# A change to a kernel

A Trainium2 kernel in Tile. Each change is traced through the code before it is run; then its result is given, and at the end why.

## The inputs

From the reference program:

~~~python
D_MODEL = 2048
BATCH = 1
SEQ = 256
DEPTH = 1
SSM_HEAD_DIM = 64
SSM_HEADS = D_MODEL // SSM_HEAD_DIM
D_SSM = SSM_HEADS * SSM_HEAD_DIM
SSM_GROUPS = 8
HEADS_PER_GROUP = SSM_HEADS // SSM_GROUPS
D_STATE = 128
CONV_WIDTH = 4
SSD_CHUNK = 128
D_XBC = D_SSM + 2 * SSM_GROUPS * D_STATE
ATT_HEAD_DIM = 128
ATT_HEADS = D_MODEL // ATT_HEAD_DIM
D_ATT = ATT_HEADS * ATT_HEAD_DIM
DILATION_PAIRS = ((128, 1), (512, 4), (2048, 16))
ATT_BLOCK = 128
D_MIX = D_SSM + D_ATT
IN_SPLITS = (D_SSM,
             D_SSM + D_XBC,
             D_SSM + D_XBC + SSM_HEADS,
             D_SSM + D_XBC + SSM_HEADS + D_ATT,
             D_SSM + D_XBC + SSM_HEADS + 2 * D_ATT)
D_IN_PROJ = D_SSM + D_XBC + SSM_HEADS + 3 * D_ATT
D_FF = 4 * D_MODEL
EPS = 1e-6
kernel_name = "hymba_ssd_dilated_swa_sqrelu"
_drawn_inputs = setup_inputs
def setup_inputs(seed: int = 0) -> dict:
    key = jax.random.key(seed)
    ks = jax.random.split(key, 16)
    L = DEPTH
    def gain(k, n):
        return 1.0 + 0.1 * jax.random.normal(k, (L, n), jnp.float32)
    dt0 = jnp.exp(jax.random.uniform(ks[5], (L, SSM_HEADS), jnp.float32,
                                     math.log(1e-3), math.log(1e-1)))
    dt_bias = dt0 + jnp.log(-jnp.expm1(-dt0))
    return {
        "x": jax.random.normal(ks[0], (BATCH, SEQ, D_MODEL), jnp.float32),
        "norm_mix_pre": gain(ks[1], D_MODEL),
        "w_in": jax.random.normal(ks[2], (L, D_MODEL, D_IN_PROJ), jnp.float32) * D_MODEL ** -0.5,
        "conv_w": jax.random.normal(ks[3], (L, CONV_WIDTH, D_XBC), jnp.float32) * CONV_WIDTH ** -0.5,
        "conv_b": 0.01 * jax.random.normal(ks[4], (L, D_XBC), jnp.float32),
        "dt_bias": dt_bias,
        "a_log": jnp.log(jax.random.uniform(ks[6], (L, SSM_HEADS), jnp.float32, 1.0, 16.0)),
        "d_skip": gain(ks[7], SSM_HEADS),
        "ssm_norm_w": gain(ks[8], D_SSM),
        "w_out": jax.random.normal(ks[9], (L, D_MIX, D_MODEL), jnp.float32) * D_MIX ** -0.5,
        "norm_mix_post": gain(ks[10], D_MODEL),
        "norm_mlp_pre": gain(ks[11], D_MODEL),
        "w_up": jax.random.normal(ks[12], (L, D_MODEL, D_FF), jnp.float32) * D_MODEL ** -0.5,
        "w_down": jax.random.normal(ks[13], (L, D_FF, D_MODEL), jnp.float32) * D_FF ** -0.5,
        "norm_mlp_post": gain(ks[14], D_MODEL),
    }
def setup_inputs(seed=0):
    import zlib
    import numpy as np
    out = dict(_drawn_inputs(seed))
    spreads = {}
    factors = {'conv_b': 5.587}
    for name, (base, spread) in spreads.items():
        noise = np.random.default_rng([zlib.crc32(name.encode()), seed]).standard_normal(out[name].shape)
        drawn = base * np.exp(spread * noise) if base else spread * noise
        out[name] = __import__('jax').numpy.asarray(drawn.astype(out[name].dtype))
    for name, factor in factors.items():
        out[name] = (out[name] * factor).astype(out[name].dtype)
    return out
~~~

## The kernel

This version passes the check below. Parts that the changes do not touch are left out, as marked.

~~~python
from collections import deque
from contextlib import ExitStack
import numpy as np
import concourse.bass as bass
import concourse.tile as tile
from concourse import mybir
from concourse._compat import with_exitstack
F32 = mybir.dt.float32
F32R = mybir.dt.float32r
BF16 = mybir.dt.bfloat16
AF = mybir.ActivationFunctionType
ALU = mybir.AluOpType
P = 128
S = 256
D = 2048
NT = S // P
NK = D // P
DSSM = 2048
NG = 8
HPG = 4
HD = 64
NST = 128
NH = 16
DH = 128
DFF = 8192
EPS = 1e-6
COL_Z = 0
COL_X = DSSM
COL_B = COL_X + DSSM
COL_C = COL_B + NG * NST
COL_DT = COL_C + NG * NST
COL_Q = COL_DT + 32
COL_K = COL_Q + NH * DH
COL_V = COL_K + NH * DH
NB = 512
KB = 2
MASKED = -1.0e30
PAIRS = ((128, 1), (512, 4), (2048, 16))
AHEAD = 1_000_000
BUFS = 5
EARLY = 5
LATE = 3
WARM = 6
STAY = 4
EIGHT = 8
FINE = 4
# ... lines 47 to 53 left out
    def ln_count(q, k):
        d = q[:, None] - k[None, :]
        n = sum(((d >= 0) & (d <= w) & (d % r == 0)).astype(np.int64) for w, r in PAIRS)
        return np.where(n > 0, np.log(np.maximum(n, 1)), MASKED)
# ... lines 58 to 61 left out
def hymba_layer(ctx: ExitStack, tc: tile.TileContext, x, norm_mix_pre, w_in, conv_w, conv_b, dt_bias, a_log,
# ... lines 63 to 65 left out
    w_in, w_out, w_up, w_down = w_in[0], w_out[0], w_up[0], w_down[0]
    xt = x[0].rearrange("(t p) d -> p t d", p=P)
    ot = out[0].rearrange("(t p) d -> p t d", p=P)
    cp = ctx.enter_context(tc.tile_pool(name="cp", bufs=1))
    edge = ctx.enter_context(tc.tile_pool(name="edge", bufs=1, side="right"))
    edge.tile([P, 120], F32, name="edge_r")
    wp = ctx.enter_context(tc.tile_pool(name="wp", bufs=1))
    pacc = ctx.enter_context(tc.tile_pool(name="pacc", bufs=6, space=bass.MemoryType.PSUM))
    psm = ctx.enter_context(tc.tile_pool(name="psm", bufs=2, space=bass.MemoryType.PSUM))
    dram = ctx.enter_context(tc.tile_pool(name="dram", bufs=1, space=bass.MemoryType.DRAM))
    qp = ctx.enter_context(tc.tile_pool(name="qp", bufs=NK // 4))
    ma = ctx.enter_context(tc.tile_pool(name="ma", bufs=4))
    us = []
    def quad(shape, dtype=F32R):
        return qp.tile(shape, dtype, name="q", tag="q")
    def oct_(pool, shape, dtype=F32R):
        return pool.tile(shape, dtype, name="m", tag="m")
    def new_u():
        us[:] = [quad([P, 4, 2, S]) for _ in range(NK // 4)]
    def u(k):
        return us[k // 4][:, k % 4]
    new_u()
    mix = [tuple(oct_(ma, [P, EIGHT, S]) for _ in range(2)) for _ in range(2)]
    def part(k):
        return *mix[k // EIGHT], k % EIGHT
    cst = cp.tile([P, consts.shape[1]], F32, name="cst")
# ... lines 92 to 96 left out
    ones = cp.tile([P, P], F32, name="ones")
    half = cp.tile([P, 16], F32, name="half")
    cp.tile([P, 80], F32, name="edge_l")
    def bank():
        return pacc.tile([P, NB], F32, name="acc")
    def psmall():
        return psm.tile([P, NB], F32, name="ps")
    def rsqrt_mean(dst, sums, n):
        m = cp.tile(list(sums.shape), F32, name="rm", bufs=2)
        nc.vector.tensor_scalar(m, sums, 1.0 / n, EPS, op0=ALU.mult, op1=ALU.add)
        nc.gpsimd.tensor_tensor(dst, m, half[:, :sums.shape[1]], op=ALU.pow)
    def split(hi, lo, src, scale=None):
        if scale is None:
            return (nc.scalar.activation(hi, src, AF.Copy),
                    nc.vector.tensor_tensor(lo, src, hi.bitcast(F32), op=ALU.subtract))
        return (nc.scalar.activation(hi, src, AF.Copy, scale=scale),
                nc.vector.scalar_tensor_tensor(lo, src, scale, hi.bitcast(F32), op0=ALU.mult, op1=ALU.subtract))
    def fetch(src, k0, c0, step=KB, into=None):
        raw = wp.tile([P, KB, NB], F32, name="raw", bufs=4) if into is None else into
        for j in range(0, KB, step):
            rs = slice((k0 + j) * P, (k0 + j + step) * P)
            nc.sync.dma_start(raw[:, j:j + step], src[rs, c0:c0 + NB].rearrange("(k p) n -> p k n", p=P))
        return raw
    def parts():
        return [wp.tile([P, KB, NB], F32R, name=n, bufs=BUFS) for n in ("hi", "lo")]
    behind = []
    def weights(src, k0, c0, fetch=fetch):
        with tc.high_priority(offset=AHEAD):
            raw = fetch(src, k0, c0)
            hi, lo = parts()
            with ExitStack() as order:
                while behind:
                    order.enter_context(tc.issue_after(behind.pop().ins))
                split(hi, lo, raw)
        return hi, lo
    waiting = deque()
    def pump(n=1):
        for _ in range(n):
            if waiting:
                work = waiting.popleft()
                if next(work, work) is not work:
                    waiting.append(work)
    def drain():
        while waiting:
            pump()
    def row_tiles(src, c0, ks, acc, acts, first=True, last=True, lag=0, at_end=None, pumps=1, fetch=fetch):
        held = {}
        n = len(ks)
        for i in range(n + lag):
# ... lines 146 to 160 left out
            pump(pumps)
    def gemm_tokens(src, c0, acts, nk, lag=0, at_end=None, pumps=1):
        acc = [bank() for _ in range(NT)]
        row_tiles(src, c0, range(nk // KB), acc, acts, True, True, lag, at_end, pumps)
        return acc
    def features():
        return [bank().rearrange("p (b s) -> p b s", b=2) for _ in range(4)]
    def products(acc, hi, lo, k0, order):
        for f, j in order:
            nc.tensor.matmul(acc[f], hi[:, j, f * P:(f + 1) * P], u(k0 + j), start=k0 + j == 0, stop=False,
                             skip_group_check=True)
        for f, j in order:
            nc.tensor.matmul(acc[f][:, 0], lo[:, j, f * P:(f + 1) * P], u(k0 + j)[:, 0], start=False,
                             stop=k0 + j == NK - 1, skip_group_check=True)
    def gemm_features(src, c0):
        acc = features()
        for k0 in range(0, NK, KB):
            hi, lo = weights(src, k0, c0)
            edges = k0 in (0, NK - KB)
            for fs in [(f,) for f in range(4)] if edges else [range(4)]:
                products(acc, hi, lo, k0, [(f, j) for f in fs for j in range(KB)])
            pump()
        return acc
    def added(dst, acc):
        with tc.high_priority(offset=AHEAD):
            for f, a in enumerate(acc):
                nc.scalar.activation(dst[:, f], a[:, 1], AF.Copy)
                nc.vector.tensor_tensor(dst[:, f], a[:, 0], dst[:, f], op=ALU.add)
    def act_u(k):
        t = us[k // 4]
        return t[:, :, 0], t[:, :, 1], k % 4
    sq1 = cp.tile([P, NT, 4], F32, name="sq1")
    rstd = cp.tile([P, NT], F32, name="rstd")
    par = cp.tile([P, P], F32, name="par")
    cw = cp.tile([P, 4, 32], F32, name="cw")
    bias_b = cp.tile([P, 32], F32, name="bias_b")
    a_b = cp.tile([P, 32], F32, name="a_b")
    skip_b = cp.tile([P, 32], F32, name="skip_b")
# ... lines 199 to 202 left out
    xp = xp_.enter_context(tc.tile_pool(name="xp", bufs=1, side="right", reuse_waits="tile"))
    xs0 = xp.tile([P, NT, D], F32, name="xs0")
    pre = xp.tile([16, P], F32, name="pre")
    rows = xp.tile([64, P], F32, name="rows")
    crow = xp.tile([P, P], F32, name="crow")
    def warm(n):
        p = psmall()
        for _ in range(n):
            nc.tensor.matmul(p[:, 0:P], ones, ones, start=True, stop=True)
    def load_x(k0):
        cs = slice(k0 * P, (k0 + KB) * P)
        nc.sync.dma_start(xs0[:, :, cs], xt[:, :, cs])
    def load_parameters():
        for r, src in enumerate((norm_mlp_pre, ssm_norm_w)):
            nc.sync.dma_start(rows[16 * r:16 * r + 16], src[0].rearrange("(k p) -> k p", p=P))
        nc.sync.dma_start(rows[32:64], conv_b[0].rearrange("(k p) -> k p", p=P))
        nc.sync.dma_start(crow, conv_w[0].rearrange("w (k p) -> (w k) p", p=P))
        nc.sync.dma_start(cst[:, P:], consts[:, P:])
        for dst, src in ((bias_b, dt_bias), (a_b, a_log), (skip_b, d_skip)):
            nc.sync.dma_start(dst, src[0].partition_broadcast(P))
    def turn_parameters():
        q = psmall()
        nc.tensor.transpose(q[:, 0:64], rows, ident[0:64, 0:64])
        nc.tensor.transpose(q[:, P:2 * P], crow, ident)
        nc.vector.tensor_copy(par[:, 16:80], q[:, 0:64])
        nc.vector.tensor_copy(cw.rearrange("p a b -> p (a b)"), q[:, P:2 * P])
    spare = [bank() for _ in range(2)]
    def turn_x(k0):
        q = [psmall() for _ in range(KB)] if k0 % (2 * KB) else spare
        for f in range(KB):
            for t in range(NT):
                ks = slice((k0 + f) * P, (k0 + f + 1) * P)
                nc.tensor.transpose(q[f][:, t * P:(t + 1) * P], xs0[:, t, ks], ident)
        return q
    def split_x(k0, q, f):
        return split(u(k0 + f)[:, 0], u(k0 + f)[:, 1], q[f][:, :S], w_pre[:, k0 + f:k0 + f + 1])
    def squares(i):
        c, t = divmod(i, NT)
        junk = xp.tile([P, NB], BF16, name="junk", bufs=2)
        nc.scalar.activation(junk, xs0[:, t, c * NB:(c + 1) * NB], AF.Square, accum_out=sq1[:, t, c:c + 1])
    def first_block():
        acc = features()
        raws = {}
        def load(k0):
            raws[k0] = fetch(w_in, k0, COL_B, step=1 if k0 < FINE else KB)
        def part(k0, hi, lo, js):
            split(hi[:, js], lo[:, js], raws[k0][:, js])
# ... lines 250 to 286 left out
    with tc.high_priority(offset=2 * AHEAD), tc.manual_schedule():
# ... lines 288 to 295 left out
    sq = cp.tile([P, NT], F32, name="sq")
    nc.vector.tensor_reduce(sq, sq1, axis=mybir.AxisListType.X, op=ALU.add)
    rsqrt_mean(rstd, sq, D)
    def over_partitions(dst, col):
        p = psmall()
        for t in range(NT):
            dg = cp.tile([P, P], F32, name="dg", bufs=2)
            nc.vector.tensor_scalar(dg, ident, col[:, t:t + 1], None, op0=ALU.mult)
            nc.tensor.matmul(p[:, t * P:(t + 1) * P], ones, dg, start=True, stop=True)
        nc.vector.tensor_copy(dst, p[:, :S])
    rbc = cp.tile([P, S], F32, name="rbc")
    over_partitions(rbc, rstd)
    rbq = cp.tile([P, S], F32, name="rbq")
    nc.vector.tensor_scalar(rbq, rbc, DH ** -0.5, None, op0=ALU.mult)
    mid = ExitStack()
    mp = mid.enter_context(tc.tile_pool(name="mp", bufs=1))
    ssd = ExitStack()
    sp1 = ssd.enter_context(tc.tile_pool(name="sp1", bufs=1, side="right", reuse_waits="tile"))
    dt = cp.tile([P, NT, 32], F32, name="dt")
    dA = cp.tile([P, NT, 32], F32, name="dA")
    acs = cp.tile([P, NT, 32], F32, name="acs")
    eacs = cp.tile([P, 32], F32, name="eacs")
    toend = cp.tile([P, 32], F32, name="toend")
    acs_d = dram.tile([32, S], F32, name="acs_d")
    def steps():
        raw = sp1.tile([P, NK, 32], F32, name="raw_dt")
        nc.scalar.dma_start(raw, w_in[:, COL_DT:COL_DT + 32].rearrange("(k p) n -> p k n", p=P))
        wdt = sp1.tile([P, NK, 64], F32R, name="wdt")
        split(wdt[:, :, 0:32], wdt[:, :, 32:64], raw)
        yield
        yield
        acc = psmall()
        for k in range(NK):
            nc.tensor.matmul(acc[:64, :S], wdt[:, k], u(k)[:, 0], start=k == 0, stop=False)
            nc.tensor.matmul(acc[:64, :S], wdt[:, k], u(k)[:, 1], start=False, stop=k == NK - 1)
        both = sp1.tile([64, S], F32, name="both")
        nc.vector.tensor_copy(both, acc[:64, :S])
        yield
        p = psmall()
        for t in range(NT):
            nc.tensor.matmul(p[:, t * 32:(t + 1) * 32], both[:, t * P:(t + 1) * P], two[:64], start=True, stop=True)
        y = sp1.tile([P, NT, 32], F32, name="dt_y")
        for t in range(NT):
            nc.vector.scalar_tensor_tensor(y[:, t], p[:, t * 32:(t + 1) * 32], rstd[:, t:t + 1], bias_b,
                                           op0=ALU.mult, op1=ALU.add)
        e = sp1.tile([P, NT, 32], F32, name="dt_e")
        nc.vector.scalar_tensor_tensor(e, y, -1.0, y, op0=ALU.mult, op1=ALU.min)
        nc.scalar.activation(e, e, AF.Exp)
        r = sp1.tile([P, NT, 32], F32, name="dt_r")
        nc.vector.tensor_scalar(r, e, 2.0, None, op0=ALU.add)
        nc.vector.reciprocal(r, r)
        s = sp1.tile([P, NT, 32], F32, name="dt_s")
        nc.vector.tensor_mul(s, e, r)
        q = sp1.tile([P, NT, 32], F32, name="dt_q")
        nc.vector.tensor_mul(q, s, s)
        h = sp1.tile([P, NT, 32], F32, name="dt_h")
# ... lines 352 to 356 left out
        ea = sp1.tile([P, 32], F32, name="dt_a")
# ... lines 358 to 364 left out
        for t in range(NT):
            nc.tensor.matmul(p[:, t * 32:(t + 1) * 32], triu, dA[:, t], start=True, stop=True)
        nc.tensor.matmul(p[:, 64:96], ones, dA[:, 0], start=True, stop=True)
        nc.vector.tensor_copy(acs.rearrange("p t h -> p (t h)"), p[:, 0:64])
        nc.scalar.activation(eacs, acs[:, 1], AF.Exp)
# ... lines 370 to 372 left out
        for t in range(NT):
            nc.tensor.matmul(p[:32, t * P:(t + 1) * P], dA[:, t], triu, start=True, stop=True)
        rowed = sp1.tile([32, S], F32, name="rowed")
        nc.vector.tensor_copy(rowed, p[:32, :S])
        nc.scalar.dma_start(acs_d, rowed)
    def conv_block(c0, ft0, acc=None):
        acc = acc or gemm_features(w_in, c0)
        dst = mp.tile([P, 4, S], F32, name="cT", bufs=5)
        for b in range(2):
            added(dst[:, 2 * b:2 * b + 2], acc[2 * b:2 * b + 2])
        for b in range(2):
            pad = sp1.tile([P, 2, S + 3], F32, name="pad", bufs=2)
            nc.gpsimd.memset(pad[:, :, 0:3], 0.0)
            nc.vector.tensor_tensor(pad[:, :, 3:], dst[:, 2 * b:2 * b + 2], rbc[:, None, :].to_broadcast([P, 2, S]),
                                    op=ALU.mult)
            for f in range(2):
                ft = ft0 + 2 * b + f
                d = dst[:, 2 * b + f]
                nc.vector.tensor_scalar(d, pad[:, f, 3:], cw[:, 3, ft:ft + 1], None, op0=ALU.mult)
                for w in (2, 1, 0):
                    nc.vector.scalar_tensor_tensor(d, pad[:, f, w:w + S], cw[:, w, ft:ft + 1], d,
                                                   op0=ALU.mult, op1=ALU.add)
                nc.scalar.activation(d, d, AF.Silu, bias=cb[:, ft:ft + 1])
        return dst
    def gate_block(c0):
        acc = gemm_tokens(w_in, c0, act_u, NK)
        dst = mp.tile([P, NT, NB], F32, name="tk", bufs=3)
        for t in range(NT):
            nc.scalar.activation(dst[:, t], acc[t], AF.Silu, scale=rstd[:, t:t + 1])
        return dst
    def ssd_group(sp, g, bT, cT, xT, z):
        hs = slice(HPG * g, HPG * (g + 1))
        bc = sp.tile([P, HPG, S], F32, name="bc")
        nc.scalar.dma_start(bc, acs_d[hs].partition_broadcast(P))
        p = psmall()
        for c in range(NT):
            cs = slice(c * P, (c + 1) * P)
            nc.tensor.matmul(p[:, cs], bT[:, cs], cT[:, cs], start=True, stop=True)
        nc.tensor.transpose(p[:, S:S + P], bT[:, 0:P], ident)
        cbm = sp.tile([P, NT, P], F32, name="cbm")
        nc.vector.tensor_tensor(cbm, p[:, :S].rearrange("p (c i) -> p c i", c=NT),
                                triu[:, None, :].to_broadcast([P, NT, P]), op=ALU.mult)
        bn = sp.tile([P, P], F32, name="bn")
        nc.vector.tensor_copy(bn, p[:, S:S + P])
# ... lines 417 to 420 left out
        xs = sp.tile([P, NT, HPG, HD], F32, name="xs")
        nc.scalar.activation(xs.rearrange("p c r d -> p c (r d)"), p, AF.Copy)
        xdt = sp.tile([P, NT, HPG, HD], F32, name="xdt")
        for c in range(NT):
            nc.vector.tensor_tensor(xdt[:, c], xs[:, c], dt[:, c, hs, None].to_broadcast([P, HPG, HD]), op=ALU.mult)
        xdd = sp.tile([P, HPG, HD], F32, name="xdd")
        nc.gpsimd.tensor_tensor(xdd, xdt[:, 0], toend[:, hs, None].to_broadcast([P, HPG, HD]), op=ALU.mult)
        for c in range(NT):
            nc.gpsimd.tensor_tensor(xs[:, c], xs[:, c], skip_b[:, hs, None].to_broadcast([P, HPG, HD]), op=ALU.mult)
        yield
        for c in range(NT):
            m = bc[:, :, c * P:(c + 1) * P]
            for r in range(HPG):
                h = HPG * g + r
                nc.vector.tensor_scalar(m[:, r], m[:, r], acs[:, c, h:h + 1], 0.0, op0=ALU.subtract, op1=ALU.min)
            nc.scalar.activation(m, m, AF.Exp)
            nc.vector.tensor_tensor(m, m, cbm[:, c, None, :].to_broadcast([P, HPG, P]), op=ALU.mult)
        p = psmall()
        nc.tensor.matmul(p[:, :S], bn, xdd.rearrange("p r d -> p (r d)"), start=True, stop=True)
        st = sp.tile([P, HPG * HD], F32, name="st")
        nc.vector.tensor_copy(st, p[:, :S])
        yield
        nc.tensor.matmul(p[:, S:], cT[:, P:], st, start=True, stop=True)
        yo = sp.tile([P, HPG, HD], F32, name="yo")
        nc.vector.tensor_tensor(yo, p[:, S:].rearrange("p (r d) -> p r d", r=HPG),
                                eacs[:, hs, None].to_broadcast([P, HPG, HD]), op=ALU.mult)
        nc.gpsimd.tensor_tensor(xs[:, 1], xs[:, 1], yo, op=ALU.add)
        p = psmall().rearrange("p (c r d) -> p c r d", c=NT, r=HPG)
        for c in range(NT):
            for r in range(HPG):
                nc.tensor.matmul(p[:, c, r], bc[:, r, c * P:(c + 1) * P], xdt[:, c, r], start=True, stop=True)
        yg = sp.tile([P, NT, HPG * HD], F32, name="yg")
        nc.vector.tensor_tensor(yg, p.rearrange("p c r d -> p c (r d)"), xs.rearrange("p c r d -> p c (r d)"),
                                op=ALU.add)
        nc.vector.tensor_tensor(yg, yg, z, op=ALU.mult)
        gs = sp.tile([P, NT], F32, name="gs")
        for c in range(NT):
            junk = sp.tile([P, HPG * HD], BF16, name="gj")
            nc.scalar.activation(junk, yg[:, c], AF.Square, accum_out=gs[:, c:c + 1])
        gr = sp.tile([P, NT], F32, name="gr")
# ... lines 461 to 474 left out
    sp = ssd.enter_context(tc.tile_pool(name="sp", bufs=2, side="right", reuse_waits="tile"))
    for hb in range(2):
        bT = conv_block(COL_B + hb * NB, 16 + 4 * hb, first if hb == 0 else None)
        if hb == 0:
            waiting.append(steps())
# ... lines 480 to 487 left out
    def attention(ap, h, qT, kT, v):
        s = psmall()
        nc.tensor.matmul(s[:, 0:P], qT[:, 0:P], kT[:, 0:P], start=True, stop=True)
        nc.tensor.matmul(s[:, P:3 * P], qT[:, P:], kT, start=True, stop=True)
        sm = ap.tile([P, 3 * P], F32, name="sm", bufs=3)
        mx = ap.tile([P, 2], F32, name="mx", bufs=3)
        den = ap.tile([P, 2], F32, name="den", bufs=3)
        spans = ((slice(0, P), m0), (slice(P, 3 * P), m1))
        for t, (cs, mk) in enumerate(spans):
            nc.vector.tensor_tensor_reduce(sm[:, cs], s[:, cs], mk, op0=ALU.add, op1=ALU.min, scale=-1.0,
                                           scalar=3.0e38, accum_out=mx[:, t:t + 1])
            nc.scalar.activation(sm[:, cs], sm[:, cs], AF.Exp, bias=mx[:, t:t + 1], scale=-1.0,
                                 accum_out=den[:, t:t + 1])
        nc.vector.reciprocal(den, den)
        for t, (cs, mk) in enumerate(spans):
            nc.vector.tensor_scalar(sm[:, cs], sm[:, cs], den[:, t:t + 1], None, op0=ALU.mult)
        yield
        p = psmall()
# ... lines 506 to 508 left out
        pT = ap.tile([P, 3 * P], F32, name="pT", bufs=3)
        nc.scalar.activation(pT, p[:, :3 * P], AF.Copy)
        yield
        o = psmall()
        nc.tensor.matmul(o[:, :S], v[:, 0], pT[:, :S], start=True, stop=False)
        nc.tensor.matmul(o[:, P:S], v[:, 1], pT[:, S:], start=False, stop=True)
        h_, l_, i = part(NH + h)
        split(h_[:, i], l_[:, i], o[:, :S])
    def queries(c0, scale):
        acc = gemm_features(w_in, c0)
        dst = mp.tile([P, 4, S], F32, name="cT", bufs=5)
        for b in range(2):
            d = dst[:, 2 * b:2 * b + 2]
            added(d, acc[2 * b:2 * b + 2])
            nc.vector.tensor_tensor(d, d, scale[:, None, :].to_broadcast([P, 2, S]), op=ALU.mult)
        return dst
    for hb in range(4):
        qT = queries(COL_Q + hb * NB, rbq)
        kT = queries(COL_K + hb * NB, rbc)
        if hb == 0:
            drain()
            ssd.close()
            mb = ctx.enter_context(tc.tile_pool(name="mb", bufs=4, side="right", reuse_waits="tile"))
            mix.extend(tuple(oct_(mb, [P, EIGHT, S]) for _ in range(2)) for _ in range(2))
            ap_ = ExitStack()
            ap = ap_.enter_context(tc.tile_pool(name="ap", bufs=2, side="right", reuse_waits="tile"))
        acc = gemm_tokens(w_in, COL_V + hb * NB, act_u, NK)
        v = mp.tile([P, NT, NB], F32, name="tk", bufs=3)
# ... lines 537 to 540 left out
    ssq = cp.tile([P, NT, 4], F32, name="ssq")
    ssh = cp.tile([P, NT, 4], F32, name="ssh")
    rm = cp.tile([P, NT], F32, name="rmix")
    rmlp = cp.tile([P, NT], F32, name="rmlp")
    rff = cp.tile([P, NT], F32, name="rff")
    def columns(n):
        return slice(n * NB, (n + 1) * NB)
    acc = [bank() for _ in range(2 * NT)]
    for k in range(EARLY):
        for b in range(2):
            row_tiles(w_out, b * NB, [k], acc[b::2], part, k == 0, False, pumps=2 if k < 2 else 1)
    assert not waiting
    ap_.close()
    mid.close()
    pp = ctx.enter_context(tc.tile_pool(name="pp", bufs=1, reuse_waits="tile"))
    turns = {"raw": 0, "hl": 0}
    def raw_tile():
        turns["raw"] += 1
        if turns["raw"] % 3:
            return wp.tile([P, KB, NB], F32, name="raw", bufs=4)
        return pp.tile([P, KB, NB], F32, name="raw_p", bufs=2)
    def hl_tiles():
        turns["hl"] += 1
        if turns["hl"] % (BUFS + 1):
            return parts()
        return [pp.tile([P, KB, NB], F32R, name=n) for n in ("hi_p", "lo_p")]
    def strip(dtype=F32):
        return pp.tile([P, NB], dtype, name="uu", tag="uu", bufs=2)
    def quarters(t):
        return t.rearrange("p (i s) -> p i s", s=P)
    class Mix:
        def __init__(self, k):
            self.k = k
        def ready(self):
            pass
        def block(self, j, t):
            h_, l_, r = part(self.k * KB + j)
            return tuple(v[:, r, t * P:(t + 1) * P] for v in (h_, l_))
        def whole(self):
            h_, l_, r = part(self.k * KB)
            return tuple(v[:, r:r + KB].bitcast(F32).rearrange("p j (t s) -> p j t s", t=NT) for v in (h_, l_))
        kept = {}
        room = []
        def two(self):
            return quad([P, 2, 2, 4, P])
        def tile(self):
            if not self.room:
                two = self.two()
                self.room.extend(two[:, i] for i in (1, 0))
            return self.room.pop()
        def source(self):
            a = strip()
            h_, l_ = self.whole()
            nc.vector.tensor_tensor(a.rearrange("p (j t s) -> p j t s", j=KB, t=NT), h_, l_, op=ALU.add)
            return quarters(a)
        def sums(self):
            if self.k not in self.kept:
                a, c = self.source(), quarters(strip())
                nc.vector.tensor_tensor(c[:, 0:2], a[:, 0::3], a[:, 1:2].to_broadcast([P, 2, P]), op=ALU.subtract)
                nc.vector.tensor_tensor(c[:, 2], a[:, 0], c[:, 1], op=ALU.add)
                nc.vector.tensor_tensor(c[:, 3], a[:, 2], c[:, 2], op=ALU.subtract)
                d = self.tile()
                split(d[:, 0], d[:, 1], c)
                self.kept[self.k] = d
            self.d = self.kept[self.k]
        def summed(self, i):
            return self.d[:, 0, i], self.d[:, 1, i]
    class Pre(Mix):
        kept = {}
        room = []
        def block(self, j, t):
            v = u(self.k * KB + j)
            return tuple(v[:, i, t * P:(t + 1) * P] for i in range(2))
        def whole(self):
            r = self.k * KB % 4
            v = us[self.k * KB // 4][:, r:r + KB].bitcast(F32)
            return tuple(v[:, :, i].rearrange("p j (t s) -> p j t s", t=NT) for i in range(2))
        def two(self):
            return oct_(ma, [P, 2, 2, 4, P])
    hid = []
    class Hidden(Mix):
        def raw(self):
            r = self.k * KB % EIGHT
            return hid[self.k * KB // EIGHT][:, r:r + KB]
        split_ = {}
        def ready(self):
            if self.k % 2 == 0 or self.k - 1 not in self.split_:
                v = quad([P, 2, 4, S])
                r = self.k // 2 * 4 % EIGHT
                split(v[:, 0], v[:, 1], hid[self.k // 2 * 4 // EIGHT][:, r:r + 4])
                self.split_[self.k // 2 * 2] = v
            self.v = self.split_[self.k // 2 * 2]
            if self.k % 2:
                del self.split_[self.k - 1]
        def block(self, j, t):
            return tuple(self.v[:, i, self.k % 2 * KB + j, t * P:(t + 1) * P] for i in range(2))
        def source(self):
            return self.raw().rearrange("p j (t s) -> p (j t) s", t=NT)
        room = []
        def sums(self):
            self.kept = {}
            super().sums()
    def aside():
        return [pp.tile([P, 3, NB], F32R, name=n) for n in ("xh", "xl")]
    class Group:
        def __init__(self, src, n, acts, by_seven):
            self.src, self.n, self.acts, self.by_seven = src, n, acts, by_seven
        def fetch(self):
            self.raw = [raw_tile() for _ in range(KB)]
            self.hl = [None, None]
            cs = slice(self.n * NB, (self.n + 2) * NB)
            for j in (1, 0) if self.by_seven else (0, 1):
                k = self.acts.k * KB + j
                nc.sync.dma_start(self.raw[j].rearrange("p b n -> p (b n)"), self.src[k * P:(k + 1) * P, cs])
        def add(self):
            if not self.by_seven:
                return
            self.x = pp.tile([P, 3, NB], F32, name="xr")
            (a0, b0), (a1, b1) = ((r[:, 0], r[:, 1]) for r in self.raw)
            e0, s, t4 = (self.x[:, i] for i in range(3))
            for dst, p, q in ((e0, a0, b0), (s, b0, b1), (b0, e0, b1), (t4, b0, a1)):
                nc.vector.tensor_tensor(dst, p, q, op=ALU.add)
        def part(self, j, tiles):
            self.hl[j] = tiles
            split(*tiles, self.raw[j])
        def divide(self):
            self.acts.ready()
            for j in (1, 0) if self.by_seven else (0, 1):
                if self.hl[j] is None:
                    self.part(j, hl_tiles())
            if self.by_seven:
                self.xhl = aside()
                split(*self.xhl, self.x)
        def plain(self, acc, first=False, last=False, ts=(0, 1), bs=(0, 1)):
            for j in range(KB):
                hi, lo = self.hl[j]
                for t in ts:
                    a_h, a_l = self.acts.block(j, t)
                    for b in bs:
                        a = acc[b + 2 * t]
                        nc.tensor.matmul(a, a_h, hi[:, b], start=first and j == 0, stop=False)
                        nc.tensor.matmul(a, a_h, lo[:, b], start=False, stop=False)
                        nc.tensor.matmul(a, a_l, hi[:, b], start=False, stop=last and j == KB - 1)
        def seven(self, acc, more, first, last):
            block, summed = self.acts.block, self.acts.summed
            (a0, e1), (a1, b1) = ([[v[:, b] for v in hl] for b in range(2)] for hl in self.hl)
            e0, s, t4 = ([v[:, i] for v in self.xhl] for i in range(3))
            for dst, (a_h, a_l), (hi, lo), own in (
                    (acc[0], block(1, 0), a1, False), (acc[1], summed(3), b1, False),
                    (more[0], block(0, 0), a0, True), (more[2], summed(2), e1, True),
                    (more[1], summed(1), e0, True), (more[3], summed(0), s, True), (acc[2], block(1, 1), t4, False)):
                nc.tensor.matmul(dst, a_h, hi, start=own and first, stop=False)
                nc.tensor.matmul(dst, a_h, lo, start=False, stop=False)
                nc.tensor.matmul(dst, a_l, hi, start=False, stop=own and last)
    groups = []
    def plan(src, n, kind, order):
        first = len(groups)
        groups.extend(Group(src, n, kind(abs(k)), by_seven) for k, by_seven in order)
        return range(first, len(groups))
    def order_of(ks, by_seven):
        return [(k, k in by_seven) for k in ks]
    at = {"fetch": 0, "add": 0, "sums": 0, "divide": 0}
    def advance(to, sums=True):
        with tc.high_priority(offset=AHEAD):
            for what, last in (("fetch", to + 2), ("divide", to), ("add", to + 1), ("sums", to + 1)):
                while at[what] <= min(last, len(groups) - 1):
                    g = groups[at[what]]
                    if what == "divide" and at["add"] == at["divide"]:
                        g.add()
                        at["add"] += 1
                    if what == "sums":
                        if g.by_seven:
                            g.acts.sums()
                    else:
                        getattr(g, what)()
                    at[what] += 1
    def run(unit, acc, more, combine=None, hooks={}, to=None, started=False):
        sevens = [i for i in unit if groups[i].by_seven]
        for i in unit[:to]:
            advance(i + 2)
            if i in sevens:
                groups[i].seven(acc, more, i == sevens[0], i == sevens[-1])
            else:
                groups[i].plain(acc, first=i == unit[0] and not started, last=i == unit[-1])
            if sevens and i == sevens[-1]:
                combine(more)
            if i - unit[0] in hooks:
                hooks[i - unit[0]]()
    def combined(r):
        def combine(more):
            u_ = strip()
            nc.scalar.activation(r[0, 0], more[0], AF.Copy)
            nc.vector.tensor_tensor(u_, r[0, 0], more[2], op=ALU.subtract)
            nc.vector.tensor_tensor(r[1, 0], more[3], u_, op=ALU.add)
            nc.vector.tensor_tensor(r[0, 1], more[1], u_, op=ALU.add)
            nc.vector.tensor_tensor(r[1, 1], more[3], r[0, 1], op=ALU.add)
        return combine
    def final(r, acc, t, b):
        nc.vector.tensor_tensor(r[t, b], acc[b + 2 * t], r[t, b], op=ALU.subtract if b else ALU.add)
    def four():
        return {(t, b): pp.tile([P, NB], F32, name="r", bufs=4) for t in range(NT) for b in range(2)}
    def squared(r, acc, t, b, n):
        nc.scalar.activation(acc[b + 2 * t], r, AF.Square, accum_out=ssq[:, t, n:n + 1])
    def weighted(r, n):
        nc.vector.tensor_mul(r, r, wpost[:, n])
    def some_of(t):
        v = cp.tile([P, 1], F32, name="some", bufs=4)
        nc.vector.tensor_scalar(v, ssq[:, t, 0:1], ssq[:, t, 1:2], D * EPS, op0=ALU.add, op1=ALU.add)
        return v
    def scale_of(dst, t, some):
        v = cp.tile([P, 1], F32, name="mean", bufs=2)
        nc.vector.tensor_scalar(v, ssq[:, t, 2:3], some, None, op0=ALU.add)
        m = cp.tile([P, 1], F32, name="mean", bufs=2)
        nc.vector.tensor_scalar(m, ssq[:, t, 3:4], v, 1.0 / D, op0=ALU.add, op1=ALU.mult)
        nc.gpsimd.tensor_tensor(dst[:, t:t + 1], m, half[:, 0:1], op=ALU.pow)
    def load_wpost(pool, src):
        w = oct_(pool, [P, 4, NB], F32)
        nc.gpsimd.dma_start(w.rearrange("p n c -> p (n c)"), src[0].partition_broadcast(P))
        return w
    wo0 = plan(w_out, 0, Mix, order_of(range(EARLY, 16), (6, 9, 12)))
    wo1 = plan(w_out, 2, Mix, order_of((0, 1, 6, 2, 4, 3, 9, 5, 12, 7, 8, 10, 11, 13, 14, 15), (6, 4, 9, 12, 8)))
    up = [plan(w_up, 2 * n, Pre,
               order_of(range(8), ()) if n == 0 else
               order_of((0, 1, 3, 2, 5, 4, 7, 6), (3, 5, 7)) if n < 7 else
               order_of((0, 1, 3, 2, 5, 4, 6, 7), (3, 5))) for n in range(8)]
    down = [plan(w_down, 2 * n, Hidden, order_of(range(32), range(4, 27, 3) if n == 0 else range(3, 25, 3)))
            for n in range(2)]
    region = tc.manual_schedule()
    region.__enter__()
    more = [psmall(), bank(), psmall(), bank()]
    r0 = four()
    def first_end():
        for t in range(NT):
            for b in range(2):
                final(r0, acc, t, b)
                squared(r0[t, b], acc, t, b, b)
        for t in range(NT):
            some[t] = some_of(t)
    some = {}
    run(wo0, acc, more, combined(r0), {len(wo0) - 1: first_end}, started=True)
    acc, more = more, acc
    r1 = {}
    h = []
    def early_loads():
        nonlocal wpost
        wpost = load_wpost(ma, norm_mix_post)
        t4 = oct_(ma, [P, 4, NB], F32)
        r1.update({(t, b): t4[:, 2 * t + b] for t in range(NT) for b in range(2)})
    def load_h(pool, src):
        for t in range(NT):
            h.append(oct_(pool, [P, D], F32))
            nc.gpsimd.dma_start(h[t], src[:, t])
    def first_weighted():
        for t in range(NT):
            for b in range(2):
                weighted(r0[t, b], b)
    wpost = None
    run(wo1, acc, more, combined(r1),
        {5: early_loads, 8: lambda: load_h(ma, xt), 9: first_weighted}, to=-LATE)
    late = wo1[-LATE:]
    hd = dram.tile([P, NT, D], F32, name="hd")
    new_u()
    def sum_up(t, n):
        r = (r0, r1)[n // 2][t, n % 2]
        nc.vector.scalar_tensor_tensor(h[t][:, columns(n)], r, rm[:, t:t + 1], h[t][:, columns(n)],
                                       op0=ALU.mult, op1=ALU.add)
    def turn(t, n):
        for f in range(4):
            k = 4 * n + f
            nc.tensor.transpose(more[n][:, f * P:(f + 1) * P], h[t][:, k * P:(k + 1) * P], ident)
    def split_turned(t, n):
        v = quarters(strip())
        for f in range(4):
            k = 4 * n + f
            nc.scalar.activation(v[:, f], more[n][:, f * P:(f + 1) * P], AF.Copy, scale=w_mlp[:, k:k + 1])
        hi, lo = (us[n][:, :, i, t * P:(t + 1) * P] for i in range(2))
        nc.vector.tensor_copy(hi, v)
        nc.vector.tensor_tensor(lo, v, hi.bitcast(F32), op=ALU.subtract)
    def square_sums(t):
        for n in range(4):
            nc.scalar.activation(strip(BF16), h[t][:, columns(n)], AF.Square, accum_out=ssh[:, t, n:n + 1])
        v = cp.tile([P, 1], F32, name="some", bufs=4)
        nc.vector.tensor_reduce(v, ssh[:, t], axis=mybir.AxisListType.X, op=ALU.add)
        m = cp.tile([P, 1], F32, name="mean", bufs=2)
        nc.vector.tensor_scalar(m, v, D * EPS, 1.0 / D, op0=ALU.add, op1=ALU.mult)
        nc.gpsimd.tensor_tensor(rmlp[:, t:t + 1], m, half[:, 0:1], op=ALU.pow)
        nc.gpsimd.dma_start(hd[:, t], h[t])
    def last_of(t, b):
        final(r1, acc, t, b)
        squared(r1[t, b], acc, t, b, 2 + b)
        if b == 0:
            weighted(r1[t, b], 2)
            return
        scale_of(rm, t, some[t])
        nc.gpsimd.tensor_mul(r1[t, b], r1[t, b], wpost[:, 3])
    lead = up[0][:LATE]
    x_, y_, z_ = (groups[i] for i in late)
    g0, g1, g2 = (groups[i] for i in lead)
    advance(late[-1])
    with tc.high_priority(offset=AHEAD):
        g0.part(0, [v[:, 0:KB] for v in aside()])
    for b in range(2):
        for g in (x_, y_, z_):
            g.plain(acc, last=g is z_, ts=(0,), bs=(b,))
        last_of(0, b)
    sum_up(0, 0)
    sum_up(0, 1)
    x_.plain(acc, ts=(1,))
    advance(lead[0])
    y_.plain(acc, ts=(1,))
# ... lines 851 to 853 left out
    with tc.high_priority(offset=AHEAD):
        g1.part(0, hl_tiles())
    split_turned(0, 0)
    z_.plain(acc, last=True, ts=(1,))
    advance(lead[1])
    split_turned(0, 1)
    g0.plain(acc, first=True, ts=(0,))
    for b in range(2):
        last_of(1, b)
    turn(0, 2)
    g1.plain(acc, ts=(0,))
# ... lines 865 to 868 left out
    with tc.high_priority(offset=AHEAD):
# ... lines 870 to 873 left out
    split_turned(0, 2)
    g0.plain(acc, first=True, ts=(1,))
    split_turned(1, 1)
    advance(lead[2])
    sum_up(1, 2)
    g1.plain(acc, ts=(1,))
# ... lines 880 to 882 left out
    g2.plain(acc, ts=(0,))
    turn(1, 3)
    split_turned(1, 2)
    g2.plain(acc, ts=(1,))
# ... lines 887 to 890 left out
    def up_end(r, acc, n):
        def end():
            for t in range(NT):
                for b in range(2):
                    if n:
                        final(r, acc, t, b)
                    nc.scalar.activation(r[t, b], r[t, b] if n else acc[b + 2 * t], AF.Relu, scale=rmlp[:, t:t + 1])
                    nc.scalar.activation(r[t, b], r[t, b], AF.Square)
            ending.append((r, acc, n))
        return end
    def turned():
        r, acc, n = ending.popleft()
        hid.append(oct_(mb if n < 4 else ma, [P, EIGHT, S], F32))
        for t in range(NT):
            for b in range(2):
                bk = acc[b + 2 * t]
                for f in range(4):
                    nc.tensor.transpose(bk[:, f * P:(f + 1) * P], r[t, b][:, f * P:(f + 1) * P], ident)
                nc.scalar.activation(hid[n][:, 4 * b:4 * b + 4, t * P:(t + 1) * P],
                                     bk.rearrange("p (f s) -> p f s", f=4), AF.Copy)
    for n in range(8):
        r = four()
        unit = up[n] if n else up[0][LATE:]
        hooks = {len(unit) - 1: up_end(r, acc, n)}
        if n:
            hooks[1] = turned
        else:
            hooks.update({i: Pre(k).sums for i, k in ((0, 3), (1, 5), (2, 7))})
        run(unit, acc, more, combined(r), hooks, started=n == 0)
        acc, more = more, acc
    r0 = four()
    run(down[0], acc, more, combined(r0), {1: turned, 31: first_end})
    acc, more = more, acc
    h.clear()
    r1.clear()
    def late_loads():
        nonlocal wpost
        wpost = load_wpost(mb, norm_mlp_post)
        t4 = oct_(mb, [P, 4, NB], F32)
        r1.update({(t, b): t4[:, 2 * t + b] for t in range(NT) for b in range(2)})
    run(down[1], acc, more, combined(r1),
        {8: late_loads, 18: lambda: load_h(mb, hd), 20: first_weighted}, to=-LATE)
    late = down[1][-LATE:]
    advance(late[-1])
    def finish(t):
        def end(b):
            final(r1, acc, t, b)
            squared(r1[t, b], acc, t, b, 2 + b)
            weighted(r1[t, b], 2 + b)
        return end
    def results(t):
        scale_of(rff, t, some[t])
        for n, cs in enumerate((slice(0, 256), slice(256, 512), *(slice(c, c + NB) for c in (512, 1024, 1536)))):
            q = max(n - 1, 0)
            r = (r0, r1)[q // 2][t, q % 2]
            nc.vector.scalar_tensor_tensor(h[t][:, cs], r[:, cs.start - q * NB:cs.stop - q * NB], rff[:, t:t + 1],
                                           h[t][:, cs], op0=ALU.mult, op1=ALU.add)
            (nc.sync, nc.scalar)[n % 2].dma_start(ot[:, t, cs], h[t][:, cs])
    for t in range(NT):
        for b in range(2):
            for i in late:
                groups[i].plain(acc, last=i == late[-1], ts=(t,), bs=(b,))
            finish(t)(b)
        results(t)
    region.__exit__(None, None, None)
_INS = ['x', 'norm_mix_pre', 'w_in', 'conv_w', 'conv_b', 'dt_bias', 'a_log', 'd_skip', 'ssm_norm_w', 'w_out',
        'norm_mix_post', 'norm_mlp_pre', 'w_up', 'w_down', 'norm_mlp_post']
def kernel(**inputs):
    import concourse.bacc as _bacc
    from concourse.bass_utils import run_bass_kernel_spmd as _run
    nc = _bacc.Bacc("TRN2", target_bir_lowering=False, num_devices=1)
    given = {name: np.ascontiguousarray(inputs[name]) for name in _INS}
    given["consts"] = constants()
    arrays, args = {}, []
    for name, a in given.items():
        arrays[f"in_{name}_dram"] = a
        args.append(nc.dram_tensor(f"in_{name}_dram", a.shape, mybir.dt.from_np(a.dtype), kind="ExternalInput").ap())
    args.append(nc.dram_tensor("out_0_dram", (1, S, D), F32, kind="ExternalOutput").ap())
# ... lines 969 to 973 left out
~~~

## The check

Each version is built for the chip and then run in the instruction-level simulator with its race detector on. The run must end, and the outputs must be finite and agree with the reference within bounds. A version can fail by a data race, a semaphore race, a deadlock, NaN or inf, wrong values, a read of memory that it has not written, or a refusal by the build. The simulator fills memory that was never written with NaN and refuses most reads of bytes that still belong to an earlier tile. Tile gives a tile its slot at its first write; tiles of one tag take their slots in the order in which the code first writes them, while other ready work may be reordered; a deadlock over slots is found when the kernel is built. The race detector takes semaphore waits and drains, with what follows from them, as order. Queue order serves between TensorE's matmuls and transposes, except in the row-tile case below; on another engine it does not order a compute instruction's write after an earlier compute instruction's read, whatever the distance. It also counts as data races, when nothing orders them, two engines on one PSUM bank and 32-partition quadrant, reads included; two matmuls from different row tiles of one tiling mode into one bank and quadrant; and two Pool instructions in which different Q7 cores both read or both write the same 16 partitions, the cores being counted from each operand's start partition. A wait on an engine's compute instruction covers its earlier compute instructions. Most reads of SBUF or PSUM bytes last written under another tensor's name are refused, padding included.

## Change 1, to the kernel above

~~~diff
--- before.py
+++ after.py
@@ -596,7 +596,7 @@
         def sums(self):
             if self.k not in self.kept:
                 a, c = self.source(), quarters(strip())
-                nc.vector.tensor_tensor(c[:, 0:2], a[:, 0::3], a[:, 1:2].to_broadcast([P, 2, P]), op=ALU.subtract)
+                nc.vector.tensor_tensor(c[:, 0:2], a[:, 1::2], a[:, 0:2], op=ALU.subtract)
                 nc.vector.tensor_tensor(c[:, 2], a[:, 0], c[:, 1], op=ALU.add)
                 nc.vector.tensor_tensor(c[:, 3], a[:, 2], c[:, 2], op=ALU.subtract)
                 d = self.tile()
@@ -652,14 +652,16 @@
             for j in (1, 0) if self.by_seven else (0, 1):
                 k = self.acts.k * KB + j
                 nc.sync.dma_start(self.raw[j].rearrange("p b n -> p (b n)"), self.src[k * P:(k + 1) * P, cs])
+            if self.by_seven:
+                nc.gpsimd.dma_start(self.raw[0][:, 1], self.src[k * P + P:(k + 2) * P, (self.n + 1) * NB:cs.stop],
+                                    accum_op=ALU.add)
         def add(self):
             if not self.by_seven:
                 return
             self.x = pp.tile([P, 3, NB], F32, name="xr")
-            (a0, b0), (a1, b1) = ((r[:, 0], r[:, 1]) for r in self.raw)
-            e0, s, t4 = (self.x[:, i] for i in range(3))
-            for dst, p, q in ((e0, a0, b0), (s, b0, b1), (b0, e0, b1), (t4, b0, a1)):
-                nc.vector.tensor_tensor(dst, p, q, op=ALU.add)
+            nc.vector.tensor_tensor(self.x[:, 0], self.raw[0][:, 1], self.raw[0][:, 0], op=ALU.subtract)
+            nc.vector.tensor_tensor(self.x[:, 1:3], self.raw[1], self.x[:, 0:1].to_broadcast([P, KB, NB]),
+                                    op=ALU.subtract)
         def part(self, j, tiles):
             self.hl[j] = tiles
             split(*tiles, self.raw[j])
@@ -668,6 +670,8 @@
             for j in (1, 0) if self.by_seven else (0, 1):
                 if self.hl[j] is None:
                     self.part(j, hl_tiles())
+                if j and self.by_seven:
+                    self.add()
             if self.by_seven:
                 self.xhl = aside()
                 split(*self.xhl, self.x)
@@ -683,12 +687,12 @@
                         nc.tensor.matmul(a, a_l, hi[:, b], start=False, stop=last and j == KB - 1)
         def seven(self, acc, more, first, last):
             block, summed = self.acts.block, self.acts.summed
-            (a0, e1), (a1, b1) = ([[v[:, b] for v in hl] for b in range(2)] for hl in self.hl)
-            e0, s, t4 = ([v[:, i] for v in self.xhl] for i in range(3))
+            (a0, s), (a1, b1) = ([[v[:, b] for v in hl] for b in range(2)] for hl in self.hl)
+            x0, x1, x2 = ([v[:, i] for v in self.xhl] for i in range(3))
             for dst, (a_h, a_l), (hi, lo), own in (
                     (acc[0], block(1, 0), a1, False), (acc[1], summed(3), b1, False),
-                    (more[0], block(0, 0), a0, True), (more[2], summed(2), e1, True),
-                    (more[1], summed(1), e0, True), (more[3], summed(0), s, True), (acc[2], block(1, 1), t4, False)):
+                    (more[0], block(0, 0), a0, True), (more[3], summed(0), s, True),
+                    (more[2], summed(2), x0, True), (more[1], summed(1), x2, True), (acc[2], block(1, 1), x1, False)):
                 nc.tensor.matmul(dst, a_h, hi, start=own and first, stop=False)
                 nc.tensor.matmul(dst, a_h, lo, start=False, stop=False)
                 nc.tensor.matmul(dst, a_l, hi, start=False, stop=own and last)
@@ -699,15 +703,12 @@
         return range(first, len(groups))
     def order_of(ks, by_seven):
         return [(k, k in by_seven) for k in ks]
-    at = {"fetch": 0, "add": 0, "sums": 0, "divide": 0}
+    at = {"fetch": 0, "sums": 0, "divide": 0}
     def advance(to, sums=True):
         with tc.high_priority(offset=AHEAD):
-            for what, last in (("fetch", to + 2), ("divide", to), ("add", to + 1), ("sums", to + 1)):
+            for what, last in (("fetch", to + 2), ("divide", to), ("sums", to + 1)):
                 while at[what] <= min(last, len(groups) - 1):
                     g = groups[at[what]]
-                    if what == "divide" and at["add"] == at["divide"]:
-                        g.add()
-                        at["add"] += 1
                     if what == "sums":
                         if g.by_seven:
                             g.acts.sums()
@@ -730,13 +731,13 @@
         def combine(more):
             u_ = strip()
             nc.scalar.activation(r[0, 0], more[0], AF.Copy)
-            nc.vector.tensor_tensor(u_, r[0, 0], more[2], op=ALU.subtract)
+            nc.vector.tensor_tensor(u_, more[2], r[0, 0], op=ALU.add)
             nc.vector.tensor_tensor(r[1, 0], more[3], u_, op=ALU.add)
             nc.vector.tensor_tensor(r[0, 1], more[1], u_, op=ALU.add)
             nc.vector.tensor_tensor(r[1, 1], more[3], r[0, 1], op=ALU.add)
         return combine
     def final(r, acc, t, b):
-        nc.vector.tensor_tensor(r[t, b], acc[b + 2 * t], r[t, b], op=ALU.subtract if b else ALU.add)
+        nc.vector.tensor_tensor(r[t, b], acc[b + 2 * t], r[t, b], op=ALU.add)
     def four():
         return {(t, b): pp.tile([P, NB], F32, name="r", bufs=4) for t in range(NT) for b in range(2)}
     def squared(r, acc, t, b, n):
@@ -757,13 +758,13 @@
         w = oct_(pool, [P, 4, NB], F32)
         nc.gpsimd.dma_start(w.rearrange("p n c -> p (n c)"), src[0].partition_broadcast(P))
         return w
-    wo0 = plan(w_out, 0, Mix, order_of(range(EARLY, 16), (6, 9, 12)))
+    wo0 = plan(w_out, 0, Mix, order_of((5, 6, 7, 9, 10, 8, 11, 12, 13, 14, 15), (6, 9, 8, 12)))
     wo1 = plan(w_out, 2, Mix, order_of((0, 1, 6, 2, 4, 3, 9, 5, 12, 7, 8, 10, 11, 13, 14, 15), (6, 4, 9, 12, 8)))
     up = [plan(w_up, 2 * n, Pre,
                order_of(range(8), ()) if n == 0 else
-               order_of((0, 1, 3, 2, 5, 4, 7, 6), (3, 5, 7)) if n < 7 else
+               order_of((0, 2, 3, 1, 5, 4, 7, 6), (3, 1, 5, 7)) if n < 7 else
                order_of((0, 1, 3, 2, 5, 4, 6, 7), (3, 5))) for n in range(8)]
-    down = [plan(w_down, 2 * n, Hidden, order_of(range(32), range(4, 27, 3) if n == 0 else range(3, 25, 3)))
+    down = [plan(w_down, 2 * n, Hidden, order_of(range(32), range(4, 29, 3) if n == 0 else range(3, 28, 3)))
             for n in range(2)]
     region = tc.manual_schedule()
     region.__enter__()
@@ -915,7 +916,7 @@
         if n:
             hooks[1] = turned
         else:
-            hooks.update({i: Pre(k).sums for i, k in ((0, 3), (1, 5), (2, 7))})
+            hooks.update({i: Pre(k).sums for i, k in ((0, 3), (1, 1), (2, 5), (3, 7))})
         run(unit, acc, more, combined(r), hooks, started=n == 0)
         acc, more = more, acc
     r0 = four()
~~~

### Trace

1. The diff by hunk:
   - `sums`: c[0] and c[1] come from `a[:, 1::2]` minus `a[:, 0:2]`.
   - `fetch`: an added `nc.gpsimd.dma_start(..., accum_op=ALU.add)` into `raw[0][:, 1]`, for seven-product groups.
   - `add`: two VectorE instructions into `xr`; the in-place write of raw is gone.
   - `divide`: calls `add()` after `part(1)`.
   - `seven`: new operands and a new order of products over `acc[0..2]` and `more[0..3]`.
   - `at`/`advance`: the "add" stage is removed.
   - `combined`, `final`: signs.
   - `wo0`, `up`, `down`: more groups use seven products. `up[1..6]` adds k=1; `up[7]` is unchanged.
   - The hooks of `up[0]`: `Pre(k).sums` in order 3, 1, 5, 7 at hooks 0 to 3 (before: 3, 5, 7 at 0 to 2). This touches the `ma` pool, tag "m".

2. `sums` quarters run `(j t s)`, so a[0]=A11, a[1]=A21, a[2]=A12, a[3]=A22 (row is token tile, column is j). `1::2` gives quarters 1 and 3 and `0:2` gives 0 and 1, shapes [P,2,P] each. So c0=A21−A11, c1=A22−A21, c2=A11+A22−A21, c3=A12−c2. Both inputs start at partition 0.

3. Which rows does the accumulating DMA read? The loop order is (1, 0) when `by_seven`, so the last `k` is `acts.k*KB`. Rows `k*P+P:(k+2)*P` are the j=1 block, 128 rows. Columns `(n+1)*NB` to `(n+2)*NB` are the second half. That is B22, [128, 512], added to B12: s=B12+B22. Accumulating DMAs are SWDGE only according to the Trainium skill, and this one is issued from gpsimd. It must follow the sync DMA that wrote the same bytes. Both are Tile accesses of one tile, so a read-modify-write dependency on `raw[0]` becomes a semaphore wait.

4. `add`: x0=s−B11, x1=B21−x0, x2=B22−x0=B11−B12. `self.x[:, 0:1].to_broadcast([P, KB, NB])` matches `raw[1]` [P,2,NB]. The write to x[:,1:3] does not overlap x[:,0]. `raw[0]` and `raw[1]` are read before a later fetch takes their slots, since `add` counts as an accessor. `self.x` is written before `split(*self.xhl, self.x)`, because `add()` is called inside the loop and that split comes after it.

5. The algebra:
   - more0=A11·B11, more3=(A21−A11)s, more2=c2·x0, more1=(A22−A21)(B11−B12).
   - u=more2+more0=A11(B12+B22)+(A22−A21)(B12+B22−B11).
   - r01=more1+u=A11·B12+A11·B22+(A22−A21)B22. With acc1's c3·B22 it becomes A11·B12+A12·B22.
   - r10=more3+u=A21·B11+A22(s−B11). With acc2's A22·(B21−s+B11) it becomes A21·B11+A22·B21.
   - r11=more3+r01=A21·B12+A22·B22.
   - r00 plus acc0 is A11·B11+A12·B21.
   
   All four are positive, so `final` with add everywhere is right. Values hold.

6. Do the start and stop flags survive? Each unit begins with a plain group, which opens acc (0, 0) or finds it already open (5 with started=True). Each ends with a plain group (15, 6 or 7, 31). `down[1]` sevens end at 27, before the three late groups 29, 30, 31, so `combine` still runs inside `run`. Nothing breaks here.

7. Slots of `qp` for Mix: wo0 makes 6, 9, 8, 12 and wo1 adds 4. Five halves take three quads, as the old five keys did. The last reader is group 8 in wo1, before the late groups. `new_u` then finds releases already in program order.

8. Slots of `ma` (bufs=4, one tag, 8 KiB each). In order of first write after the mix tiles: `wpost`, `h[0]`, `h[1]`, `t4`, then the tiles that `Pre.two` makes, then `hid[4]` onward, because `oct_(mb if n < 4 else ma, ...)`. Which `Pre` keys share a tile? `tile()` makes one when `room` is empty and hands out two halves.
   - Before: Pre(3) and Pre(5) share the first tile, Pre(7) sits alone in the second.
   - Now: Pre(3) and Pre(1) share the first, Pre(5) and Pre(7) share the second.
   
   Could `advance` reach the sums earlier and alter that pairing? `sums` goes to i+3; from up[0] index 3 to 7 it reaches up[1] position 2 only at i=7, after hooks 0 to 3. The pairing stands.

9. When are those tiles released? A tile is released after all its accessors. `up[7]` has order (0,1,3,2,5,4,6,7) with sevens (3,5). Before, tile two (key 7) was last read in up[6], so it was free in up[7]. Now tile one is read in up[7] at position 2 (key 3) and tile two at position 4 (key 5). Both stay live past position 1.

10. What needs an `ma` slot by then? `hooks[1] = turned` in unit n handles n−1. Unit 5 writes `hid[4]`, unit 6 `hid[5]`, unit 7 `hid[6]`, after position 1. `wpost` and `t4` gave their slots to the two Pre tiles, `h[0]` and `h[1]` to `hid[4]` and `hid[5]`. `hid[4]` and `hid[5]` are read by Hidden groups 16 to 23, in `down`. At `hid[6]`'s first write, live tiles are Pre one, Pre two, `hid[4]`, `hid[5]`: four of four. No slot is free.

11. Can it merely wait for position 2? The first write of `hid[6]` is the ScalarE `nc.scalar.activation(hid[n][...], bk..., AF.Copy)`. It would wait for the release of Pre tile one, which follows `groups[i].seven` at position 2 of up[7]. After `acc, more = more, acc`, the `acc` that `turned` uses is unit 7's `more`, so `bk` is `more[0..3]`. The position 2 seven writes `more[0]`, `more[3]`, `more[2]`, `more[1]`, and those writes must follow the ScalarE reads of `bk`. For instance, the `summed(0)` product into `more[3]` reads tile one and must follow the activation that reads `more[3]`, which belongs to `hid[6]` itself and waits for the slot. The circle closes: activation needs slot, slot needs the seven's matmuls, matmuls need the activation. All of it is inside `tc.manual_schedule()`, and even free reordering would not open it.

12. Does an unprinted line give another `ma` slot? The pool is opened with `bufs=4`, and the printed lines account for every one of the four. Lines left out around 851 to 890 precede the up loop's later trips and could only add demand or keep it equal. `hid[0..3]` hold `mb` until `down`, and `hid[6]` asks for `ma` anyway.

13. Other places: Pool now carries the accumulating DMAs in line with the `pow` instructions, and each waits on a fetch and on slots freed by earlier divides. `down` sevens up to 28 and 27 make instance-level `kept`, with two halves per quad as before. No separate fault stands out there.

14. Weighing: arithmetic, operands and DMA ordering hold. The pairing of Pre keys leaves five tiles wanting four slots of `ma` at the transposed write of unit 6 in up[7], with a true cycle through `more`. It occurs on every schedule and is expected to surface as the build orders the slots, before any simulated value. The forecast is a deadlock.

Verdict before the run: it deadlocks (chance of passing: 4 in 100).

### Result

The version deadlocked.

~~~text
DeadlockException: Deadlock detected!
Tile xh_7687 (needed by I-7689, InstActivation from kernel.py::110) is waiting for a slot of tag 'xh' (without tag= or offset=, a tile's tag is its name) of pool 'pp' (bufs=1); all of that tag's slots are held by xh_7644.
Tile raw_7777 (needed by I-7779, InstDMACopy from kernel.py::654) is waiting for a slot of tag 'raw' (without tag= or offset=, a tile's tag is its name) of pool 'wp' (bufs=4); all of that tag's slots are held by raw_7628, raw_7629, raw_7673, raw_7736.
If the tiles on a line above must be live at the same time, raise bufs= for their tag or give some of them another tag.
  line 970, in kernel: with tile.TileContext(nc) as tc:
~~~

## Trying a fix

Tag `xh` has one slot, and xh_7687 waits for xh_7644. Counting ids with `raw_7628` as the first raw of `up[1]` position 4, they belong to positions 3 and 2. The order `(0, 2, 3, 1, 5, 4, 7, 6)` makes both seven-product. `advance(i + 2)` splits position 3 before `hooks[1] = turned`, so ScalarE waits for the seven at position 2, which overwrites banks that `turned`'s activations, queued behind, must read. raw_7777 (position 7) only follows: raw_7628 and raw_7629 await their divide. A repair must keep position 3 plain; sevens at 2, 4, 5, 6 keep all four without a second 12 KiB pair. Steps 8 to 11's `ma` cycle lies behind it, so keys 3 and 5 must share a tile again.

~~~diff
--- before.py
+++ after.py
@@ -763,5 +763,5 @@
     up = [plan(w_up, 2 * n, Pre,
                order_of(range(8), ()) if n == 0 else
-               order_of((0, 2, 3, 1, 5, 4, 7, 6), (3, 1, 5, 7)) if n < 7 else
+               order_of((0, 2, 3, 4, 1, 5, 7, 6), (3, 1, 5, 7)) if n < 7 else
                order_of((0, 1, 3, 2, 5, 4, 6, 7), (3, 5))) for n in range(8)]
     down = [plan(w_down, 2 * n, Hidden, order_of(range(32), range(4, 29, 3) if n == 0 else range(3, 28, 3)))
@@ -917,5 +917,5 @@
             hooks[1] = turned
         else:
-            hooks.update({i: Pre(k).sums for i, k in ((0, 3), (1, 1), (2, 5), (3, 7))})
+            hooks.update({i: Pre(k).sums for i, k in ((0, 3), (1, 5), (2, 1), (3, 7))})
         run(unit, acc, more, combined(r), hooks, started=n == 0)
         acc, more = more, acc
~~~

Position 3 now asks for no `xh`, and position 4 is divided after `turned`. Positions 5 and 6 wait only for sevens whose operands are already queued ahead. Keys 1 and 7 share a tile last read in `up[6]`, which frees an `ma` slot for `hid[6]`; keys 3 and 5 free theirs before `hid[7]`. The remaining risk is three sevens in a row over one `xh` and `xr`, and the nine sums tiles of each `down` unit. Chance of passing: 85 in 100.

The patched version passed the check.

The run confirms that the two patched lines together clear the build and the check; it was not run on a chip. Neither hunk was run alone, so the hooks hunk, aimed at the `ma` cycle, is not proven. The patch cures the fault for the check and keeps all four sevens. "A repair must keep position 3 plain" is too strong: `hooks[0] = turned` would also put the copies before position 3's divide. "Keys 3 and 5 must share a tile again" is too strong as well: with the pairing of change 1, sevens on keys 3 and 1 in `up[7]` would also leave one `Pre` tile unused there.

## Why change 1 failed

The rule that decides comes from the code: `xh` has one slot, and `run` calls `advance(i + 2)` before the products of group i and before its hook. Inside `tc.manual_schedule()` ScalarE appears to keep the written order. A split emitted before `turned` must therefore not wait for a seven that needs `turned`'s copies. Before the change the sevens stood at positions 2, 4 and 6, so the second `xh` split of a unit came after the hook.

The second rule, for `ma`: four slots serve the two `Pre` tiles, `hid[4]` and `hid[5]`, so one `Pre` tile has to be out of use before `turned` writes `hid[6]` in `up[7]`. The old pairing left key 7's tile last read in `up[6]`.

On a chip. The build stops while the instructions are being ordered, so no program exists and nothing reaches a chip.

On a chip. The build stops while the instructions are being ordered, so no program exists and nothing reaches a chip.

The trace in hindsight. The verdict, a deadlock, was right, but by a cause that the message does not show: step 14 blames "The pairing of Pre keys" and `ma`, while the message names `xh` of `pp`, in `up[1]`, long before `hid[6]` is needed.

Step 13 turns to other places but weighs only the Pool queue and `down`, and so it misses the fault: sevens at positions 2 and 3 of `up[1]` share one `xh` slot across `turned`. Step 1 named the added k=1, but no step counted the spacing.

The `ma` cycle of steps 8 to 11 recounts as four live tiles plus `hid[6]`, so it is a likely second fault in the failing version, masked there and never run alone. The patched version lacks it: keys 1 and 7 share a tile that is free after `up[6]`.

To carry over. When a change adds or moves groups that use a tile prepared ahead of use, count the distance between successive users against the `bufs` of its tag, and list what the preparing engine is given in between. A hook's PSUM reads queued behind that preparation can close a cycle if the holder's matmuls overwrite those banks.
